# Two-layer modulated block: gated LRU layer, then pooled gating layer, layernorms

A Trainium2 kernel in Tile, and a series of changes to it. Each change is traced through the code, then its result is given.

The kernel first builds per-channel shift and scale values in `mods` from the modulation weights, then forms the modulated inputs `hx` (sequence) and `hcx` (context) as a high and a low `F32R` part. Layer 0 projects them with three-pass matmuls (high·high, high·low, low·high), applies the convolution, gates and scans block by block, and writes the gated result to the DRAM tiles `zd[0]`. `out_proj` multiplies by the output weights, adds the residual and normalises; layer 1 repeats the pattern with box sums in place of the scans. All loads and stores are issued on the SP queue, most staging goes through four `st` slots, and the opening phase runs under a manual schedule of PE, Activation, DVE and SP. Tile derives the semaphores and hands each tile its slot at its first write.

## The inputs

The reference program's inputs, by name, type and shape:

~~~text
x: float32 [1, 1024, 1024]
c: float32 [1, 1024]
ctx: float32 [1, 256, 1024]
c_ctx: float32 [1024]
w_mod: float32 [2, 1024, 3072]
b_mod: float32 [2, 3072]
w_in: float32 [2, 1024, 4096]
w_out: float32 [2, 2048, 1024]
ln_g: float32 [2, 1024]
ln_b: float32 [2, 1024]
conv_w: float32 [1, 4, 2048]
conv_b: float32 [1, 2048]
lru_wa: float32 [1, 2, 16, 128, 128]
lru_ba: float32 [1, 2, 2048]
lru_wx: float32 [1, 2, 16, 128, 128]
lru_bx: float32 [1, 2, 2048]
lru_lam: float32 [1, 2, 2048]
pool_w: float32 [1, 4, 512, 512]
pool_scale: float32 [1, 2048]
~~~

## The kernel

This version passes the check below.

~~~python
from contextlib import ExitStack
import concourse.bass as bass
import concourse.tile as tile
from concourse import mybir
from concourse._compat import with_exitstack
F32 = mybir.dt.float32
F32R = mybir.dt.float32r
AF = mybir.ActivationFunctionType
ALU = mybir.AluOpType
P = 128
D = 1024
T = 1024
TC = 256
TS = TC + T
DI = 2048
KD = D // P
NB = DI // P
ROWS, COLS = 16, 64
PITCH = COLS + 8
ALPHA = float(4 ** 0.25)
LN_EPS = 1e-5
LOG2E = 1.4426950408889634
GROUP_ORDER = (3, 2, 1, 0)
C_CW = 0
C_CB = C_CW + 4 * NB
C_BA = C_CB + NB
C_BX = C_BA + 2 * NB
C_LAM = C_BX + 2 * NB
C_PS = C_LAM + 2 * NB
C_BM = C_PS + NB
C_LG = C_BM + 2 * KD * 2
C_LB = C_LG + KD
C_END = C_LB + KD
@with_exitstack
def hybrid_kernel(ctx: ExitStack, tc: tile.TileContext, xT, ctxT, x, cvec, wm_ss, wm_g, w_in, w_out,
                  lru_w, pool_w, pcol, rows, cons, inv, out):
    nc = tc.nc
    act, dve, pool, pe = nc.scalar, nc.vector, nc.gpsimd, nc.tensor
    cp = ctx.enter_context(tc.tile_pool(name="cp", bufs=1))
    sb = ctx.enter_context(tc.tile_pool(name="sb", bufs=1))
    pp = ctx.enter_context(tc.tile_pool(name="pp", bufs=1, space=bass.MemoryType.PSUM))
    cnt = [0]
    def nm(s):
        cnt[0] += 1
        return f"{s}_{cnt[0]}"
    BUFS = {"h": 5, "ub": 1, "r4": 8, "st": 4, "a": 5, "e": 1, "uc": 2, "zz": 1, "s10": 1}
    WIDTH = {"h": 4096, "ub": 4096, "r4": 1024, "st": 1024, "a": TS, "e": TS, "uc": TS, "zz": 1160, "s10": 2 * TS}
    def slot(tag, name, dt=F32):
        return sb.tile([P, WIDTH[tag]], dt, tag=tag, name=nm(name), bufs=BUFS[tag])
    def ps2(name):
        return pp.tile([P, 1024], F32, tag="ps2", name=nm(name), bufs=3)
    def ps1(name):
        return pp.tile([P, 512], F32, tag="ps1", name=nm(name), bufs=2)
    def f(ap):
        return ap.bitcast(F32)
    def split(hi, lo, src, eng, copy=None):
        (copy or act.copy)(hi, src)
        eng.tensor_tensor(lo, src, f(hi), op=ALU.subtract)
    cs = cp.tile([P, KD, 32], F32, name="cs")
    nc.sync.dma_start(cs, cvec)
    con = cp.tile([P, P + 2], F32, name="con")
    nc.sync.dma_start(con, cons)
    ident, sel = con[:, 0:P], con[:, P:P + 2]
    selb = sel[:, 0:1].to_broadcast([P, P])
    pc = cp.tile([P, C_END], F32, name="pc")
    nc.sync.dma_start(pc, pcol)
    cth = slot("st", "cth")[:, :KD * 32].rearrange("p (k c) -> p k c", k=KD)
    act.activation(cth, cs, AF.Tanh, scale=0.5)
    dve.scalar_tensor_tensor(cth, cth, 1.0, cs, op0=ALU.add, op1=ALU.mult)
    dve.tensor_scalar(cs, cth, 0.5, None, op0=ALU.mult)
    NL = 2 * NB
    sp = cp.tile([P, 2, NL], F32, name="sp")
    tmp = cp.tile([P, D], F32, tag="gt", name="tmp")
    lam = pc[:, C_LAM:C_LAM + NL]
    t0, t1, t2, t3 = (tmp[:, NL * i:NL * i + NL] for i in range(4))
    two = cp.tile([P, 2], F32, name="two")
    dve.memset(two[:, 0:1], 2.0)
    dve.memset(two[:, 1:2], -0.5)
    dve.tensor_scalar(t0, lam, -1.0, None, op0=ALU.mult)
    dve.tensor_tensor(t1, lam, t0, op=ALU.min)
    dve.tensor_scalar(t2, t1, LOG2E, None, op0=ALU.mult)
    pool.tensor_tensor(t1, two[:, 0:1].to_broadcast([P, NL]), t2, op=ALU.pow)
    dve.tensor_scalar(t2, t1, 2.0, None, op0=ALU.add)
    dve.reciprocal(t3, t2)
    dve.tensor_tensor(t2, t1, t3, op=ALU.mult)
    dve.tensor_tensor(t1, t2, t2, op=ALU.mult)
    dve.memset(t3, 2.0 / 21)
    for n in range(19, 0, -2):
        dve.tensor_tensor(t3, t3, t1, op=ALU.mult)
        dve.tensor_scalar(t3, t3, 2.0 / n, None, op0=ALU.add)
    dve.tensor_tensor(t3, t3, t2, op=ALU.mult)
    dve.tensor_scalar(t0, t0, 0.0, None, op0=ALU.max)
    dve.tensor_tensor(t3, t3, t0, op=ALU.add)
    m4sp, p2sp = sp[:, 0, :], sp[:, 1, :]
    dve.tensor_scalar(m4sp, t3, -4.0, None, op0=ALU.mult)
    dve.tensor_scalar(p2sp, t3, 2.0, None, op0=ALU.mult)
    hb_ = pc[:, C_BA:C_BA + 2 * NL].rearrange("p (g n) -> p g n", g=2)
    dve.tensor_scalar(hb_, hb_, 0.5, None, op0=ALU.mult)
    mods = [cp.tile([P, KD, 4], F32, name=f"mods{l}") for l in range(2)]
    def s_tile(n):
        return cp.tile([P, 512], F32, tag="S", name=nm("S"), bufs=1)[:, :n]
    def mod_load(l, k, places=None):
        ws = [places[half] if places else slot("st", "wm") for half in range(2)]
        for half in range(2):
            nc.sync.dma_start(ws[half], wm_ss[l, k, half])
        return ws
    def mod_mv(pv, ws, s=None):
        for half, w in enumerate(ws):
            for j in range(4):
                pe.matmul(pv[32 * j:32 * j + 32, :], cs[:, 4 * half + j, :], w[:, 256 * j:256 * j + 256],
                          start=(half == 0), stop=(half == 1))
        s = s_tile(256) if s is None else s
        dve.tensor_copy(s, pv)
        return s
    def mod_mt(pt, l, k, s):
        for c in range(2):
            pe.matmul(pt[:, 2 * c:2 * c + 2], s[:, P * c:P * c + P], sel, start=True, stop=True)
        o = C_BM + (l * KD + k) * 2
        dve.tensor_scalar(mods[l][:, k, 0:2], pt[:, 0:2], pc[:, o:o + 1], None, op0=ALU.add)
        dve.tensor_scalar(mods[l][:, k, 2:4], pt[:, 2:4], 1.0, pc[:, o + 1:o + 2], op0=ALU.add, op1=ALU.add)
    def gate_tile(l):
        gt = cp.tile([P, D], F32, tag="gt", name=nm("gt"))
        nc.sync.dma_start(gt, rows[4 + l].partition_broadcast(P))
        return gt
    def gate_mv(l, c, pv=None, part=range(4)):
        pv = ps1("gv") if pv is None else pv
        for r2 in part:
            w = slot("st", "wg")
            nc.sync.dma_start(w, wm_g[l, c, r2])
            for rr in range(2):
                r = 2 * r2 + rr
                j = r % 4
                pe.matmul(pv[32 * j:32 * j + 32, :], cs[:, r, :], w[:, 512 * rr:512 * rr + 512],
                          start=(r < 4), stop=(r >= 4))
        if 3 not in part:
            return pv
        s = s_tile(512)
        dve.tensor_copy(s, pv)
        return s
    def gate_bc(gt, c, s):
        pb = ps1("gb")
        pe.matmul(pb, selb, s, start=True, stop=True)
        dve.tensor_tensor(gt[:, 512 * c:512 * c + 512], pb, gt[:, 512 * c:512 * c + 512], op=ALU.add)
    hx = [[slot("h", "hx", F32R).rearrange("p (k t) -> p k t", k=4) for _ in range(2)] for _ in range(2)]
    hcx = slot("h", "hc", F32R).rearrange("p (s k t) -> p s k t", s=2, k=KD)
    def load_raw(k):
        r = slot(("a", "a", "a", "a", "a", "e", "uc", "uc")[k], "raw")
        nc.sync.dma_start(r[:, TC:], xT[k])
        nc.sync.dma_start(r[:, :TC], ctxT[k])
        return r
    def make_h(k, r):
        m = mods[0]
        hi, lo = (hx[k // 4][s][:, k % 4, :] for s in range(2))
        act.activation(hi, r[:, TC:], AF.Identity, bias=m[:, k, 0:1], scale=m[:, k, 2:3])
        act.activation(hcx[:, 0, k, :], r[:, :TC], AF.Identity, bias=m[:, k, 1:2], scale=m[:, k, 3:4])
        dve.tensor_scalar(r[:, TC:], r[:, TC:], m[:, k, 2:3], m[:, k, 0:1], op0=ALU.mult, op1=ALU.add)
        dve.tensor_scalar(r[:, :TC], r[:, :TC], m[:, k, 3:4], m[:, k, 1:2], op0=ALU.mult, op1=ALU.add)
    def make_lo(k, r):
        hi, lo = (hx[k // 4][s][:, k % 4, :] for s in range(2))
        dve.tensor_tensor(lo, r[:, TC:], f(hi), op=ALU.subtract)
        dve.tensor_tensor(hcx[:, 1, k, :], r[:, :TC], f(hcx[:, 0, k, :]), op=ALU.subtract)
    def fetch_w(src, place=None):
        st = (slot("st", "w") if place is None else place)[:, :KD * P]
        nc.sync.dma_start(st, src)
        return st
    def split_w(st, eng):
        hi, lo = slot("r4", "whi", F32R), slot("r4", "wlo", F32R)
        split(hi, lo, st, eng)
        return [w.rearrange("p (k m) -> p k m", m=P) for w in (hi, lo)]
    def load_w(src, eng):
        return split_w(fetch_w(src), eng)
    PASSES = ((0, 0), (0, 1), (1, 0))
    def inproj(w, parts, ks=None, passes=PASSES):
        for k in range(KD) if ks is None else ks:
            for i, (sw, sh) in enumerate(passes):
                for ps, rhs in parts:
                    pe.matmul(ps, w[sw][:, k, :], rhs(sh, k), start=(k == 0 and i == 0),
                              stop=(k == KD - 1 and i == 2))
    def h0x(n):
        return lambda s, k: hx[k // 4][s][:, k % 4, 512 * n:512 * n + 512]
    def h0c(s, k):
        return hcx[:, s, k, :]
    def l0_lw(b):
        st = slot("st", "lw")
        nc.sync.dma_start(st[:, :512], lru_w[b])
        lw = slot("r4", "lw", F32R).rearrange("p (s m) -> p s m", s=2)
        split(lw[:, 0, :], lw[:, 1, :], st[:, :512], dve)
        return lw
    def l0_u(b, w):
        px, pcx = ps2("ux"), ps1("uc")
        inproj(w, [(px[:, :512], h0x(0)), (px[:, 512:], h0x(1)), (pcx[:, :TC], h0c)])
        return l0_uh(b, l0_conv(b, px, pcx))
    def l0_conv(b, px, pcx):
        uc = slot("uc", "uc")
        cw = lambda k: pc[:, C_CW + 4 * b + k:C_CW + 4 * b + k + 1]
        cb = pc[:, C_CB + b:C_CB + b + 1]
        for o, n, ps in ((0, TC, pcx), (TC, T, px)):
            act.activation(uc[:, o:o + n], ps[:, :n], AF.Identity, bias=cb, scale=cw(2))
        for o, n, ps in ((0, TC, pcx), (TC, T, px)):
            for k, d0, s0, m in ((0, 2, 0, n - 2), (1, 1, 0, n - 1), (3, 0, 1, n - 1)):
                dst = uc[:, o + d0:o + d0 + m]
                dve.scalar_tensor_tensor(dst, ps[:, s0:s0 + m], cw(k), dst, op0=ALU.mult, op1=ALU.add)
        return uc
    def l0_uh(b, uc):
        uh = slot("ub", "uh", F32R)[:, :2 * TS].rearrange("p (s t) -> p s t", s=2)
        split(uh[:, 0, :], uh[:, 1, :], uc, pool if b > 0 else dve)
        return uc, uh
    UBK = (2, 3)
    pm = ps2("pm")
    s2 = s_tile(512)
    s10w, ubw, zzw = slot("s10", "wm"), slot("ub", "wm"), slot("zz", "wm")
    wms, raws, fetched, w_first = [], [], [], []
    pu = [ps2("ux") for _ in range(2)]
    pcu = [ps1("uc") for _ in range(2)]
    def first(b, k, *passes):
        for i, (sw, sh) in passes:
            for ps, rhs in ((pu[b][:, :512], h0x(0)), (pu[b][:, 512:], h0x(1)), (pcu[b][:, :TC], h0c)):
                pe.matmul(ps, w_first[b][sw][:, k, :], rhs(sh, k), start=(k == 0 and i == 0), stop=(k == KD - 1 and i == 2))
    P0, P1, P2 = enumerate(((0, 0), (1, 0), (0, 1)))
    ET = mybir.EngineType
    with tc.manual_schedule(engines={ET.PE, ET.Activation, ET.DVE, ET.SP}):
        for k in range(KD):
            wms.append(mod_load(0, k, [ubw[:, 1024 * (2 * (k % 2) + n):][:, :1024] for n in range(2)] if k in UBK else None))
            raws.append(load_raw(k))
            if k < 2:
                fetched.append(fetch_w(w_in[0, k], (zzw, s10w)[k]))
        last_dma = fetch_w(w_in[0, NB], s10w[:, 1024:])
        fetched.append(last_dma)
        sums = [mod_mv(pm[:, :256], wms[0], s2[:, :256])]
        for k in range(KD):
            mod_mt(pm[:, 512 + 4 * k:516 + 4 * k], 0, k, sums[k])
            if k == 0:
                w_first.append(split_w(fetched[0], pool))
            make_h(k, raws[k])
            if k == 0:
                w_first.append(split_w(fetched[1], pool))
            if k:
                first(0, k - 1, P2)
                first(1, k - 1, P0, P1, P2)
            if k + 1 < KD:
                o = 256 * ((k + 1) % 2)
                sums.append(mod_mv(pm[:, o:o + 256], wms[k + 1], s2[:, o:o + 256]))
            make_lo(k, raws[k])
            first(0, k, P0, P1)
        first(1, KD - 1, P0, P1)
        for b in range(2):
            first(b, KD - 1, P2)
        w_first.append(split_w(fetched[2], pool))
        lw_first = l0_lw(0)
        uc_first = [l0_conv(0, pu[0], pcu[0])]
        uh_0 = l0_uh(0, uc_first[0])
        w_2 = load_w(w_in[0, 2], pool)
        uc_first.append(l0_conv(1, pu[1], pcu[1]))
        pg_first = ps2("g")
        inproj(w_first[2], [(pg_first[:, :512], h0x(0)), (pg_first[:, 512:], h0x(1))])
    def wout_tiles(first):
        return [slot("ub" if first == 0 and i else "h", "wo", F32R).rearrange("p (b n) -> p b n", b=4) for i in range(2)]
    def load_wout(wo, l, blk, gt, i, copy=None):
        st = slot("st", "wo")
        nc.sync.dma_start(st, w_out[l, blk])
        dve.tensor_tensor(st, st, gt, op=ALU.mult)
        split(wo[0][:, i, :], wo[1][:, i, :], st, dve, copy)
    zd = [[tc.dram_tile([4, P, T], F32, name=f"z{l}_{q}") for q in range(4)] for l in range(2)]
    x1d = tc.dram_tile([T, D], F32, name="x1")
    def l0_lru(b, uc, uh):
        lw = l0_lw(b) if b else lw_first
        s10 = slot("s10", "s10")
        ad, dd = [], []
        for d in range(2):
            col = d * NB + b
            pr, pi, pcc = ps2("gr"), ps2("gi"), ps1("gc")
            for g, pg in ((0, pr), (1, pi)):
                m0 = (2 * d + g) * P
                parts = [(pg[:, :512], TC), (pg[:, 512:], TC + 512), (pcc[:, TC * g:TC * g + TC], 0)]
                for i, (sw, su) in enumerate(PASSES):
                    for ps, o in parts:
                        n = ps.shape[1]
                        pe.matmul(ps, lw[:, sw, m0:m0 + P], uh[:, su, o:o + n], start=(i == 0), stop=(i == 2))
            a = slot("a", "a")
            it = slot("a" if d == 0 else "e", "it")
            for g, pg, dst in ((0, pr, a), (1, pi, it)):
                act.activation(dst[:, TC:], pg, AF.Tanh, bias=hb_[:, g, col:col + 1], scale=0.5)
                act.activation(dst[:, :TC], pcc[:, TC * g:TC * g + TC], AF.Tanh, bias=hb_[:, g, col:col + 1], scale=0.5)
            act.activation(s10[:, TS * d:TS * d + TS], a, AF.Tanh, bias=p2sp[:, col:col + 1], scale=p2sp[:, col:col + 1])
            act.activation(a, a, AF.Exp, bias=m4sp[:, col:col + 1], scale=m4sp[:, col:col + 1])
            dve.scalar_tensor_tensor(it, it, 1.0, uc, op0=ALU.add, op1=ALU.mult)
            ad.append(a)
            dd.append(it)
        act.activation(s10, s10, AF.Sqrt)
        for d in range(2):
            sq = s10[:, TS * d:TS * d + TS]
            dve.scalar_tensor_tensor(sq, ad[d], 1.0, sq, op0=ALU.add, op1=ALU.mult)
            (pool if d == 0 else dve).tensor_tensor(dd[d], dd[d], sq, op=ALU.mult)
        hf, hb = s10[:, :TS], s10[:, TS:]
        dve.tensor_tensor_scan(hb[:, 0:TC][:, ::-1], ad[1][:, 0:TC][:, ::-1],
                               dd[1][:, 0:TC][:, ::-1], 0.0, op0=ALU.mult, op1=ALU.add)
        dve.tensor_tensor_scan(hb[:, TC:][:, ::-1], ad[1][:, TC:][:, ::-1], dd[1][:, TC:][:, ::-1], hb[:, 0:1],
                               op0=ALU.mult, op1=ALU.add)
        dve.tensor_tensor_scan(hf, ad[0], dd[0], 0.0, op0=ALU.mult, op1=ALU.add)
        y = hf[:, TC:]
        dve.tensor_tensor(y, y, hb[:, TC:], op=ALU.add)
        return y
    def gate_silu(ps, sg):
        act.activation(sg, ps, AF.Tanh, scale=0.5)
        dve.scalar_tensor_tensor(sg, sg, 1.0, ps, op0=ALU.add, op1=ALU.mult)
    def l0_g(w):
        if w is None:
            pg = pg_first
        else:
            pg = ps2("g")
            inproj(w, [(pg[:, :512], h0x(0)), (pg[:, 512:], h0x(1))])
        sg = slot("zz", "sg")[:, :T]
        gate_silu(pg, sg)
        return sg
    gate0 = None
    held = {}
    def later(b, pos):
        nonlocal gate0
        if 2 <= b < 4:
            if pos == 0:
                if b == 2:
                    gate0 = gate_tile(0)
                held["g"] = gate_mv(0, b - 2)
            else:
                gate_bc(gate0, b - 2, held["g"])
        elif 4 <= b < 4 + KD:
            if pos == 0:
                pv = ps1("mv")
                held["m"] = mod_mv(pv[:, :256], mod_load(1, b - 4))
            else:
                mod_mt(ps1("mt"), 1, b - 4, held["m"])
    prev, wu, wg = None, w_2, None
    for b in range(NB + 1):
        if b > 1:
            wg = load_w(w_in[0, NB + b - 1], pool)
        if b < NB:
            cur = l0_u(b, wu) if b > 1 else l0_uh(1, uc_first[1]) if b else uh_0
        if prev is not None:
            if b == 1:
                sg = l0_g(None)
            y = l0_lru(b - 1, *prev)
            if 1 < b < NB - 1:
                wu = load_w(w_in[0, b + 1], dve)
            later(b, 0)
            if b == NB:
                wo0 = wout_tiles(0)
                for i in range(4):
                    load_wout(wo0, 0, i, gate0, i, dve.tensor_copy)
            if b > 1:
                sg = l0_g(wg)
            later(b, 1)
            dve.scalar_tensor_tensor(sg, y, 0.25, sg, op0=ALU.mult, op1=ALU.mult)
            nc.sync.dma_start(zd[0][(b - 1) // 4][(b - 1) % 4], sg)
        prev = cur
    vt = [None] * 8
    VT = ("a", "a", "a", "a", "a", "e", "uc", "uc")
    def load_z(l, q, tp):
        st = slot("st", "zl")
        nc.sync.dma_start(st.rearrange("p (b t) -> p b t", b=4),
                          zd[l][q][:, :, 256 * tp:256 * tp + 256].rearrange("b p t -> p b t"))
        zh, zl = slot("r4", "zh", F32R), slot("r4", "zlo", F32R)
        split(zh, zl, st, dve)
        return [t.rearrange("p (b t) -> p b t", b=4) for t in (zh, zl)]
    def out_proj(l, order, gt, residual, wo, finish):
        steps = [(q, tp) for q in range(4) for tp in range(4)]
        zs = [load_z(l, order[0], 0)]
        for n, (q, tp) in enumerate(steps):
            if tp == 0:
                nxt = wout_tiles(1) if q < 3 else None
            if n + 1 < len(steps):
                zs.append(load_z(l, order[steps[n + 1][0]], steps[n + 1][1]))
            if q < 3:
                load_wout(nxt, l, 4 * order[q + 1] + tp, gt, tp)
            z = zs.pop(0)
            for t in (2 * tp, 2 * tp + 1):
                tt = 128 * (t % 2)
                last = l == 1 and q == 3 and t == 7
                if last:
                    half = [ps1("po") for _ in range(2)]
                else:
                    po = ps2("po")
                    half = [po[:, 512 * n_:512 * n_ + 512] for n_ in range(2)]
                for ns in ((0,), (1,)) if last else ((0, 1),):
                    for i in range(4):
                        for j, (sz, sw) in enumerate(PASSES):
                            for n_ in ns:
                                pe.matmul(half[n_], z[sz][:, i, tt:tt + 128],
                                          wo[sw][:, i, 512 * n_:512 * n_ + 512],
                                          start=(i == 0 and j == 0), stop=(i == 3 and j == 2))
                if q == 0:
                    vt[t] = slot(VT[t], "v")[:, :D]
                    xr = slot("st", "xr")
                    nc.sync.dma_start(xr, residual[128 * t:128 * t + 128, :])
                    dve.scalar_tensor_tensor(vt[t], xr, ALPHA, po, op0=ALU.mult, op1=ALU.add)
                elif last:
                    finish(t, vt[t], half)
                    continue
                else:
                    dve.tensor_tensor(vt[t], po, vt[t], op=ALU.add)
                if q == 3:
                    finish(t, vt[t])
            if tp == 3:
                wo = nxt
    def norm_stats(v):
        st, mv = norm_tiles()
        for c in range(2):
            half_stats(st, v, c)
        return norm_end(st, mv)
    def norm_tiles():
        return (cp.tile([P, 2, 6], F32, tag="bn", name=nm("bn"), bufs=2),
                cp.tile([P, 3], F32, tag="mv", name=nm("mv"), bufs=4))
    def half_stats(st, v, c):
        dve.bn_stats(st[:, c, :], v[:, 512 * c:512 * c + 512])
    def norm_end(st, mv):
        dve.bn_aggr(mv[:, 0:2], st)
        dve.tensor_scalar(mv[:, 1:2], mv[:, 1:2], LN_EPS, None, op0=ALU.add)
        pool.tensor_tensor(mv[:, 1:2], mv[:, 1:2], two[:, 1:2], op=ALU.pow)
        return mv
    gs = cp.tile([P, 2, KD], F32, name="gs")
    m1 = mods[1]
    dve.tensor_tensor(gs[:, 0, :], pc[:, C_LG:C_LG + KD], m1[:, :, 2], op=ALU.mult)
    dve.tensor_tensor(gs[:, 1, :], pc[:, C_LB:C_LB + KD], m1[:, :, 2], op=ALU.mult)
    dve.tensor_tensor(gs[:, 1, :], gs[:, 1, :], m1[:, :, 0], op=ALU.add)
    h1 = [[None, None], [None, None]]
    pend = []
    LAG = 2
    lnrow = [None]
    def load_lnrow(l):
        lnrow[0] = slot("s10", "lnrow")
        nc.sync.dma_start(lnrow[0][:, :D], rows[l].partition_broadcast(P))
        nc.sync.dma_start(lnrow[0][:, D:2 * D], rows[2 + l].partition_broadcast(P))
    def finish0(t, v):
        if t == 0:
            load_lnrow(0)
        hf_ = t // 4
        if t % 4 == 0:
            h1[hf_] = [slot("h", "h1hi", F32R).rearrange("p (k t) -> p k t", k=KD),
                       slot("h" if hf_ == 0 else "ub", "h1lo", F32R).rearrange("p (k t) -> p k t", k=KD)]
        mv = norm_stats(v)
        dve.tensor_scalar(v, v, mv[:, 0:1], mv[:, 1:2], op0=ALU.subtract, op1=ALU.mult)
        pend.append((t, v))
        if t >= LAG:
            finish0b(*pend.pop(0))
    def finish0b(t, v):
        hf_ = t // 4
        pt = [ps1("tr") for _ in range(2)]
        for k in range(KD):
            pe.transpose(pt[k // 4][:, P * (k % 4):P * (k % 4) + P], v[:, P * k:P * k + P], ident)
        raw = slot("zz", "hraw")[:, :D].rearrange("p (k t) -> p k t", k=KD)
        for k in range(KD):
            act.activation(raw[:, k, :], pt[k // 4][:, P * (k % 4):P * (k % 4) + P], AF.Identity, bias=gs[:, 1, k:k + 1], scale=gs[:, 0, k:k + 1])
        tt = 128 * (t % 4)
        hi, lo = (h[:, :, tt:tt + 128] for h in h1[hf_])
        split(hi, lo, raw, dve)
        pool.tensor_tensor(v, v, lnrow[0][:, :D], op=ALU.mult)
        pool.tensor_tensor(v, v, lnrow[0][:, D:2 * D], op=ALU.add)
        nc.sync.dma_start(x1d[128 * t:128 * t + 128, :], v)
    out_proj(0, (0, 1, 2, 3), gate0, x, wo0, finish0)
    def h1x(n):
        return lambda s, k: h1[n][s][:, k, :]
    dhl = [None, None]
    def valid(t, shift=0):
        o, c = (8 + shift, 0) if shift < 0 else (shift, 8)
        return t[:, o:o + ROWS * PITCH].rearrange("p (r c) -> p r c", c=PITCH)[:, :, c:c + COLS]
    def pool_sums(w, u, a, b):
        E = 8 + ROWS * PITCH
        src, dst = u, a
        lo, hi = 0, E
        shifts = {2: (-1, 0), 4: (-1, 1), 8: (-2, 2), 16: (-4, 4)}
        size = 2
        while size <= w:
            l, r = shifts[size]
            if size < w:
                lo, hi = lo - l, hi - r
                dve.tensor_tensor(dst[:, lo:hi], src[:, lo + l:hi + l], src[:, lo + r:hi + r], op=ALU.add)
            else:
                vl, vr = valid(src, l), valid(src, r)
                dve.tensor_tensor(dst[:, :T].rearrange("p (r c) -> p r c", c=COLS), vl, vr, op=ALU.add)
            src, dst = dst, (b if dst is a else a)
            size *= 2
        s, o = src, dst
        row = lambda t, r0, n: t[:, COLS * r0:COLS * (r0 + n)]
        tt = dve.tensor_tensor
        if w == 16:
            s3 = s[:, :T].rearrange("p (r c) -> p r c", c=COLS)
            for j in range(7):
                step = 3 + 2 * j
                new = s3[:, 6 - j:6 - j + step + 1:step, :]
                old = s3[:, 7 - j:7 - j + step - 1:step - 2, :]
                tt(new, new, old, op=ALU.add)
            o3 = o[:, :T].rearrange("p (r c) -> p r c", c=COLS)
            tt(o3[:, 1:8, :], s3[:, 8:15, :], s3[:, 0:1, :].to_broadcast([P, 7, COLS]), op=ALU.add)
            tt(o3[:, 8:16, :], s3[:, 0:8, :], s3[:, 15:16, :].to_broadcast([P, 8, COLS]), op=ALU.add)
            dve.tensor_copy(o3[:, 0, :], s3[:, 0, :])
            return o, s
        tt(row(o, 1, 15), row(s, 0, 15), row(s, 1, 15), op=ALU.add)
        if w == 2:
            dve.tensor_copy(row(o, 0, 1), row(s, 0, 1))
            return o, s
        dve.tensor_copy(row(o, 0, 1), row(s, 0, 1))
        dve.tensor_copy(row(o, 16, 1), row(s, 15, 1))
        s, o = o, s
        if w == 4:
            tt(row(o, 1, 15), row(s, 0, 15), row(s, 2, 15), op=ALU.add)
            dve.tensor_copy(row(o, 0, 1), row(s, 1, 1))
            return o, s
        tt(row(o, 2, 15), row(s, 0, 15), row(s, 2, 15), op=ALU.add)
        dve.tensor_copy(row(o, 0, 2), row(s, 0, 2))
        dve.tensor_copy(row(o, 17, 2), row(s, 15, 2))
        s, o = o, s
        tt(row(o, 1, 15), row(s, 0, 15), row(s, 4, 15), op=ALU.add)
        dve.tensor_copy(row(o, 0, 1), row(s, 3, 1))
        return o, s
    def l1_pool(q, i, pu, invt):
        w = 2 << GROUP_ORDER[q]
        u = slot("uc", "upad")
        pool.memset(u[:, :17 * PITCH].rearrange("p (r c) -> p r c", c=PITCH)[:, :, 0:8], 0.0)
        uv = valid(u)
        act.copy(uv, pu.rearrange("p (r c) -> p r c", c=COLS))
        a, b = slot("e", "pa"), slot("zz", "pb")
        m, _ = pool_sums(w, u, a, b)
        m = m[:, :T]
        dve.tensor_tensor(m, m, invt, op=ALU.mult)
        m3 = m.rearrange("p (r c) -> p r c", c=COLS)
        dve.tensor_tensor(m3, m3, uv, op=ALU.subtract)
        return m
    def l1_d(i, m):
        split(dhl[0][:, i, :], dhl[1][:, i, :], m, pool)
    sgs = [[None] * 4 for _ in range(4)]
    pws = [None] * 4
    def l1_pmm(q):
        grp = GROUP_ORDER[q]
        for j in range(4):
            pz = ps2("pz")
            for k in range(4):
                for i, (sw, sd) in enumerate(PASSES):
                    for n in range(2):
                        pe.matmul(pz[:, 512 * n:512 * n + 512], pws[k][:, sw, P * j:P * j + P],
                                  dhl[sd][:, k, 512 * n:512 * n + 512],
                                  start=(k == 0 and i == 0), stop=(k == 3 and i == 2))
            blk = 4 * grp + j
            sg = sgs[q][j]
            dve.scalar_tensor_tensor(sg, pz, pc[:, C_PS + blk:C_PS + blk + 1], sg, op0=ALU.mult, op1=ALU.mult)
            nc.sync.dma_start(zd[1][grp][j], sg)
    invb = slot("s10", "inv")
    gate1 = None
    dhl = [slot("h", "dhi", F32R).rearrange("p (b t) -> p b t", b=4),
           slot("h", "dlo", F32R).rearrange("p (b t) -> p b t", b=4)]
    def l1_half(w, ps, n):
        inproj(w, [(ps[:, 512 * n:512 * n + 512], h1x(n))])
    def l1_mm(w, ps):
        inproj(w, [(ps[:, 512 * n:512 * n + 512], h1x(n)) for n in range(2)])
    for q in range(4):
        grp = GROUP_ORDER[q]
        io = (q % 2) * TS
        invt = invb[:, io:io + T]
        nc.sync.dma_start(invt, inv[grp].partition_broadcast(P))
        def g_tail(i, pg):
            sg = slot("a", "sg")[:, :T]
            act.activation(sg, pg, AF.Tanh, scale=0.5)
            dve.scalar_tensor_tensor(sg, sg, 1.0, pg, op0=ALU.add, op1=ALU.mult)
            dve.tensor_scalar(sg, sg, 0.5, None, op0=ALU.mult)
            sgs[q][i] = sg
        for i in range(4):
            blk = 4 * grp + i
            if q == 0 and i == 0:
                first = []
                for j, wb in enumerate((blk, NB + blk, blk + 1)):
                    w, ps = load_w(w_in[1, wb], dve), ps2("u1")
                    first.append((w, ps))
                    l1_half(w, ps, 0)
                    if pend:
                        finish0b(*pend.pop(0))
                for w, ps in first:
                    l1_half(w, ps, 1)
                l1_d(i, l1_pool(q, i, first[0][1], invt))
                g_tail(i, first[1][1])
                continue
            if q == 0 and i == 1:
                pu = first[2][1]
            else:
                wu = load_w(w_in[1, blk], dve)
                pu = ps2("u1")
                l1_mm(wu, pu)
            m = l1_pool(q, i, pu, invt)
            if i > 0:
                l1_d(i, m)
            wg = load_w(w_in[1, NB + blk], dve)
            pg = ps2("g1")
            l1_mm(wg, pg)
            g_tail(i, pg)
            if i == 0:
                l1_pmm(q - 1)
                l1_d(0, m)
            if i == 1:
                pws = []
                for k in range(4):
                    st = slot("st", "pw")
                    nc.sync.dma_start(st[:, :512], pool_w[grp, k])
                    pw = slot("r4", "pw", F32R).rearrange("p (s m) -> p s m", s=2)
                    split(pw[:, 0, :], pw[:, 1, :], st[:, :512], dve)
                    pws.append(pw)
            n = 4 * q + i - 5
            if 0 <= n < 10:
                if n == 0:
                    gate1 = gate_tile(1)
                c, part = n // 5, n % 5
                if part < 4:
                    held["g"] = gate_mv(1, c, held["g"] if part else None, (part,))
                else:
                    gate_bc(gate1, c, held["g"])
    wo1 = wout_tiles(1)
    for i in range(4):
        load_wout(wo1, 1, 4 * GROUP_ORDER[0] + i, gate1, i)
    l1_pmm(3)
    late = []
    def finish1(t, v, half=None):
        if t == 0:
            load_lnrow(1)
        gam, bet = lnrow[0][:, :D], lnrow[0][:, D:2 * D]
        rows_ = out[128 * t:128 * t + 128, :]
        def scale_shift(c0, c1, mv):
            dve.scalar_tensor_tensor(v[:, c0:c1], v[:, c0:c1], mv[:, 1:2], bet[:, c0:c1], op0=ALU.mult, op1=ALU.add)
        def centre(c0, c1, mv):
            dve.scalar_tensor_tensor(v[:, c0:c1], v[:, c0:c1], mv[:, 0:1], gam[:, c0:c1], op0=ALU.subtract, op1=ALU.mult)
        def on_pool(c0, c1):
            pool.tensor_tensor(v[:, c0:c1], v[:, c0:c1], gam[:, c0:c1], op=ALU.mult)
            pool.tensor_tensor(v[:, c0:c1], v[:, c0:c1], bet[:, c0:c1], op=ALU.add)
        def normalise(c0, c1, mv):
            dve.scalar_tensor_tensor(mv[:, 2:3], mv[:, 0:1], -1.0, mv[:, 1:2], op0=ALU.mult, op1=ALU.mult)
            act.activation(v[:, c0:c1], v[:, c0:c1], AF.Identity, bias=mv[:, 2:3], scale=mv[:, 1:2])
        def rest(mv, c):
            centre(0, c, mv)
            normalise(c, D, mv)
            scale_shift(0, c, mv)
            nc.sync.dma_start(rows_[:, :c], v[:, :c])
            on_pool(c, D)
            nc.sync.dma_start(rows_[:, c:], v[:, c:])
        if t < 6:
            rest(norm_stats(v), 512)
        elif t == 6:
            mv = norm_stats(v)
            late.append(lambda: rest(mv, 640))
        else:
            st, mv = norm_tiles()
            with tc.manual_schedule(engines={ET.DVE}):
                for c in range(2):
                    w = v[:, 512 * c:512 * c + 512]
                    dve.tensor_tensor(w, half[c], w, op=ALU.add)
                    half_stats(st, v, c)
                    if c == 0:
                        late.pop()()
                norm_end(st, mv)
                centre(0, D, mv)
                for c in range(2):
                    scale_shift(512 * c, 512 * c + 512, mv)
                    nc.sync.dma_start(rows_[:, 512 * c:512 * c + 512], v[:, 512 * c:512 * c + 512])
    out_proj(1, GROUP_ORDER, gate1, x1d, wo1, finish1)
def _inv_counts(np):
    def cnt(n, w):
        t = np.arange(n)
        return (np.clip(t + w // 2, 0, n) - np.clip(t - w // 2, 0, n)).astype(np.float64)
    return np.stack([(1.0 / np.outer(cnt(ROWS, w), cnt(COLS, w))).reshape(-1) for w in (2, 4, 8, 16)]).astype(np.float32)
def kernel(**inputs):
    import numpy as np
    import concourse.bacc as bacc
    from concourse.bass_utils import run_bass_kernel_spmd
    i = {k: np.asarray(v) for k, v in inputs.items()}
    col = lambda a: np.asarray(a).reshape(-1, P).T
    cvec = np.zeros((P, KD, 32), np.float32)
    cvec[:, :, 0] = col(i["c"][0])
    cvec[:, :, 1] = col(i["c_ctx"])
    wm = i["w_mod"].reshape(2, KD, P, 3, KD, P)
    wm_ss = wm[:, :, :, 0:2].transpose(0, 4, 2, 1, 3, 5)
    wm_ss = wm_ss.reshape(2, KD, P, 2, 4 * 256).transpose(0, 1, 3, 2, 4)
    wm_g = i["w_mod"][:, :, 2 * D:].reshape(2, 4, 2, P, 2, 512).transpose(0, 4, 1, 3, 2, 5).reshape(2, 2, 4, P, 1024)
    w_in = i["w_in"].reshape(2, KD, P, 2 * NB, P).transpose(0, 3, 2, 1, 4).reshape(2, 2 * NB, P, KD * P)
    w_out = i["w_out"].reshape(2, NB, P, D)
    lru = np.stack([i["lru_wa"][0, 0], i["lru_wx"][0, 0], i["lru_wa"][0, 1], i["lru_wx"][0, 1]], axis=2).reshape(NB, P, 4 * P)
    cw = i["conv_w"][0].reshape(4, NB, P).transpose(2, 1, 0).reshape(P, 4 * NB)
    bm = i["b_mod"].reshape(2, 3, KD, P)
    pcol = np.concatenate([cw, col(i["conv_b"][0]), col(i["lru_ba"][0].reshape(-1)), col(i["lru_bx"][0].reshape(-1)),
                           col(i["lru_lam"][0].reshape(-1)), col(i["pool_scale"][0]),
                           bm[:, 0:2].transpose(3, 0, 2, 1).reshape(P, -1), col(i["ln_g"][0]), col(i["ln_b"][0])], axis=1)
    assert pcol.shape == (P, C_END)
    rows = np.concatenate([i["ln_g"], i["ln_b"], i["b_mod"][:, 2 * D:]], axis=0)
    cons = np.zeros((P, P + 2), np.float32)
    cons[:, :P] = np.eye(P)
    cons[0::32, P] = 1.0
    cons[1::32, P + 1] = 1.0
    arrs = dict(xT=i["x"][0].T.reshape(KD, P, T), ctxT=i["ctx"][0].T.reshape(KD, P, TC), x=i["x"][0], cvec=cvec, wm_ss=wm_ss,
                wm_g=wm_g, w_in=w_in, w_out=w_out, lru_w=lru, pool_w=i["pool_w"][0].reshape(4, 4, P, 512), pcol=pcol,
                rows=rows, cons=cons, inv=_inv_counts(np))
    nc = bacc.Bacc("TRN2", target_bir_lowering=False, num_devices=1)
    arrays, args = {}, []
    for n, a in arrs.items():
        a = np.ascontiguousarray(a, dtype=np.float32)
        arrays[f"in_{n}_dram"] = a
        args.append(nc.dram_tensor(f"in_{n}_dram", a.shape, F32, kind="ExternalInput").ap())
    args.append(nc.dram_tensor("out_0_dram", (T, D), F32, kind="ExternalOutput").ap())
    with tile.TileContext(nc, schedule_with_timeline_sim=True) as tc:
        hybrid_kernel(tc, *args)
    r = run_bass_kernel_spmd(nc, [arrays], core_ids=[0])
    return r.results[0]["out_0_dram"].reshape(1, T, D)
~~~

## The check

Each version is built for the chip and then run in the instruction-level simulator with its race detector on. The run must end, and the outputs must be finite and agree with the reference within bounds. A version can fail by a data race (a PSUM bank conflict among them), a semaphore race, a deadlock, NaN or inf, wrong values, a read of memory that it has not written, or a refusal by the build. The simulator fills memory that was never written with NaN and refuses most reads of bytes that still belong to an earlier tile. Tile gives a tile its slot at its first write; tiles of one tag take their slots in the order in which the code first writes them, while other ready work may be reordered; a deadlock over slots is found when the kernel is built.

## Change 1, to the kernel above

~~~diff
--- before.py
+++ after.py
@@ -39,6 +39,7 @@
     cp = ctx.enter_context(tc.tile_pool(name="cp", bufs=1))
     sb = ctx.enter_context(tc.tile_pool(name="sb", bufs=1))
     pp = ctx.enter_context(tc.tile_pool(name="pp", bufs=1, space=bass.MemoryType.PSUM))
+    ET = mybir.EngineType
     cnt = [0]
     def nm(s):
         cnt[0] += 1
@@ -56,15 +57,22 @@
     def split(hi, lo, src, eng, copy=None):
         (copy or act.copy)(hi, src)
         eng.tensor_tensor(lo, src, f(hi), op=ALU.subtract)
+    def mod_load(l, k, places=None):
+        ws = [places[half] if places else slot("st", "wm") for half in range(2)]
+        for half in range(2):
+            nc.sync.dma_start(ws[half], wm_ss[l, k, half])
+        return ws
     cs = cp.tile([P, KD, 32], F32, name="cs")
-    nc.sync.dma_start(cs, cvec)
     con = cp.tile([P, P + 2], F32, name="con")
-    nc.sync.dma_start(con, cons)
+    pc = cp.tile([P, C_END], F32, name="pc")
     ident, sel = con[:, 0:P], con[:, P:P + 2]
     selb = sel[:, 0:1].to_broadcast([P, P])
-    pc = cp.tile([P, C_END], F32, name="pc")
-    nc.sync.dma_start(pc, pcol)
-    cth = slot("st", "cth")[:, :KD * 32].rearrange("p (k c) -> p k c", k=KD)
+    with tc.manual_schedule(engines={ET.SP}):
+        nc.sync.dma_start(cs, cvec)
+        cth = slot("st", "cth")[:, :KD * 32].rearrange("p (k c) -> p k c", k=KD)
+        wms = [mod_load(0, 0)]
+        nc.sync.dma_start(con, cons)
+        nc.sync.dma_start(pc, pcol)
     act.activation(cth, cs, AF.Tanh, scale=0.5)
     dve.scalar_tensor_tensor(cth, cth, 1.0, cs, op0=ALU.add, op1=ALU.mult)
     dve.tensor_scalar(cs, cth, 0.5, None, op0=ALU.mult)
@@ -158,14 +166,15 @@
     def make_lo(k, r):
         hi, lo = (hx[k // 4][s][:, k % 4, :] for s in range(2))
         dve.tensor_tensor(lo, r[:, TC:], f(hi), op=ALU.subtract)
+    def make_lo_ctx(k, r):
         dve.tensor_tensor(hcx[:, 1, k, :], r[:, :TC], f(hcx[:, 0, k, :]), op=ALU.subtract)
     def fetch_w(src, place=None):
         st = (slot("st", "w") if place is None else place)[:, :KD * P]
         nc.sync.dma_start(st, src)
         return st
-    def split_w(st, eng):
+    def split_w(st, eng, copy=None):
         hi, lo = slot("r4", "whi", F32R), slot("r4", "wlo", F32R)
-        split(hi, lo, st, eng)
+        split(hi, lo, st, eng, copy)
         return [w.rearrange("p (k m) -> p k m", m=P) for w in (hi, lo)]
     def load_w(src, eng):
         return split_w(fetch_w(src), eng)
@@ -209,7 +218,7 @@
     pm = ps2("pm")
     s2 = s_tile(512)
     s10w, ubw, zzw = slot("s10", "wm"), slot("ub", "wm"), slot("zz", "wm")
-    wms, raws, fetched, w_first = [], [], [], []
+    raws, fetched, w_first = [], [], []
     pu = [ps2("ux") for _ in range(2)]
     pcu = [ps1("uc") for _ in range(2)]
     def first(b, k, *passes):
@@ -217,10 +226,10 @@
             for ps, rhs in ((pu[b][:, :512], h0x(0)), (pu[b][:, 512:], h0x(1)), (pcu[b][:, :TC], h0c)):
                 pe.matmul(ps, w_first[b][sw][:, k, :], rhs(sh, k), start=(k == 0 and i == 0), stop=(k == KD - 1 and i == 2))
     P0, P1, P2 = enumerate(((0, 0), (1, 0), (0, 1)))
-    ET = mybir.EngineType
     with tc.manual_schedule(engines={ET.PE, ET.Activation, ET.DVE, ET.SP}):
         for k in range(KD):
-            wms.append(mod_load(0, k, [ubw[:, 1024 * (2 * (k % 2) + n):][:, :1024] for n in range(2)] if k in UBK else None))
+            if k:
+                wms.append(mod_load(0, k, [ubw[:, 1024 * (2 * (k % 2) + n):][:, :1024] for n in range(2)] if k in UBK else None))
             raws.append(load_raw(k))
             if k < 2:
                 fetched.append(fetch_w(w_in[0, k], (zzw, s10w)[k]))
@@ -241,6 +250,7 @@
                 o = 256 * ((k + 1) % 2)
                 sums.append(mod_mv(pm[:, o:o + 256], wms[k + 1], s2[:, o:o + 256]))
             make_lo(k, raws[k])
+            make_lo_ctx(k, raws[k])
             first(0, k, P0, P1)
         first(1, KD - 1, P0, P1)
         for b in range(2):
@@ -640,7 +650,7 @@
             rest(norm_stats(v), 512)
         elif t == 6:
             mv = norm_stats(v)
-            late.append(lambda: rest(mv, 640))
+            late.append(lambda: rest(mv, 512))
         else:
             st, mv = norm_tiles()
             with tc.manual_schedule(engines={ET.DVE}):
~~~

The change adds a second definition of `mod_load` and moves the `k` = 0 modulation load up beside the `cvec`, `cons` and `pcol` loads under a manual SP order, splits `make_lo` into two functions, and alters one column split in `finish1`. Two things are to be checked: whether the four `st` slots free in the order the SP queue needs, and whether `hcx[:, 1, k, :]` is written before pass `P2` reads it.

By first write the `st` tiles are: two for block 0, `cth` (written by `act.activation`, after those DMAs), two for `k` = 1, then two each for `k` = 4 to 7; blocks 2 and 3 go to `ubw`. The fifth tile, the second half of `k` = 1, needs the slot of `cth`, whose three operations need only `cs`. Block 4 waits for the `mod_mv` of `wms[0]`, PE's first work. Block 5 waits for that of block 1 (iteration 0), block 6 for block 4 (iteration 3), block 7 for block 5 (iteration 4). Those iterations use only loads queued earlier on SP, so no circle closes. `if k:` keeps `wms[k]` equal to block `k`.

`make_lo_ctx(k, raws[k])` follows `make_lo` in all eight trips and writes `hcx[:, 1, k, :]`. `P2` is pass (0, 1); its readers of slice `k - 1` stand in iteration `k`, and slice 7 is read after the loop, so Tile sees each write before its reader.

`rest(mv, 512)` covers columns 0–511 and 512–1023, the whole row.

Verdict: it passes the check.

Result: the version passed the check.

## Change 2, on top of change 1

This one passes the check and is taken as given; later changes start from it.

~~~diff
--- before.py
+++ after.py
@@ -107,11 +107,6 @@
     mods = [cp.tile([P, KD, 4], F32, name=f"mods{l}") for l in range(2)]
     def s_tile(n):
         return cp.tile([P, 512], F32, tag="S", name=nm("S"), bufs=1)[:, :n]
-    def mod_load(l, k, places=None):
-        ws = [places[half] if places else slot("st", "wm") for half in range(2)]
-        for half in range(2):
-            nc.sync.dma_start(ws[half], wm_ss[l, k, half])
-        return ws
     def mod_mv(pv, ws, s=None):
         for half, w in enumerate(ws):
             for j in range(4):
~~~

## Change 3, on top of change 2

~~~diff
--- before.py
+++ after.py
@@ -245,7 +245,6 @@
                 o = 256 * ((k + 1) % 2)
                 sums.append(mod_mv(pm[:, o:o + 256], wms[k + 1], s2[:, o:o + 256]))
             make_lo(k, raws[k])
-            make_lo_ctx(k, raws[k])
             first(0, k, P0, P1)
         first(1, KD - 1, P0, P1)
         for b in range(2):
~~~

The change removes the call `make_lo_ctx(k, raws[k])` from the main loop of the four-engine manual schedule. Two things are to be checked: whether every `hcx[:, 1, k, :]` is still written before `first` and `inproj` read it through `h0c`, and whether the first write of each `hx` low part still precedes its readers in pass `P2`.

Two functions of this version name `hcx` as a destination: `make_h`, which writes `hcx[:, 0, k, :]`, and `make_lo_ctx`, which writes `hcx[:, 1, k, :]`. The deleted line was the only call of `make_lo_ctx`; the `def` stays and never runs. All eight 256-column slices of the low half are left without a writer, while `make_h` gives the tile its slot and fills the high half.

The reader is `h0c(s, k)` with `s` = 1. `P2` unpacks to `(2, (0, 1))`, so `sh` is 1. Iteration 0 calls `first` only as `first(0, k, P0, P1)`, both passes with `sh` = 0. Iteration 1 issues `first(0, k - 1, P2)`, and its third matmul, into `pcu[0][:, :TC]`, streams `hcx[:, 1, 0, :]`. Those bytes were never written, and the read is refused there; `inproj` would read them too, but later.

The `hx` low part has its writer: `make_lo` runs in iteration `k`, before `P2` reads slice `k` in the next iteration or, for slice 7, after the loop. On a chip the context projection would take in whatever those columns held before.

Verdict: it reads memory that it has not written, or goes out of bounds.

Result: the version read memory that it had not written, or went out of bounds.

~~~text
RuntimeError: Attempt to read data for sbuf tensor hc_8_127 (id: 21) accessed memory that's uninitialized
~~~

## Change 4, on top of change 2

~~~diff
--- before.py
+++ after.py
@@ -221,10 +221,10 @@
             for ps, rhs in ((pu[b][:, :512], h0x(0)), (pu[b][:, 512:], h0x(1)), (pcu[b][:, :TC], h0c)):
                 pe.matmul(ps, w_first[b][sw][:, k, :], rhs(sh, k), start=(k == 0 and i == 0), stop=(k == KD - 1 and i == 2))
     P0, P1, P2 = enumerate(((0, 0), (1, 0), (0, 1)))
+    ET = mybir.EngineType
     with tc.manual_schedule(engines={ET.PE, ET.Activation, ET.DVE, ET.SP}):
         for k in range(KD):
-            if k:
-                wms.append(mod_load(0, k, [ubw[:, 1024 * (2 * (k % 2) + n):][:, :1024] for n in range(2)] if k in UBK else None))
+            wms.append(mod_load(0, k, [ubw[:, 1024 * (2 * (k % 2) + n):][:, :1024] for n in range(2)] if k in UBK else None))
             raws.append(load_raw(k))
             if k < 2:
                 fetched.append(fetch_w(w_in[0, k], (zzw, s10w)[k]))
~~~

The change drops the `if k:` guard, so the loop calls `mod_load` for `k` = 0 as well, and defines `ET` again before the schedule. Two things are to be checked: whether `wms[k]` holds the weights of block `k` when `mod_mv` reads it for `mod_mt`, and whether the `st` slots are released in the order in which the SP queue asks for them.

`wms` is created near the top as `wms = [mod_load(0, 0)]`, so it already has one entry when the loop starts. The loop now appends for `k` = 0 to 7 as well, which makes nine entries: `wms[0]` and `wms[1]` both hold block 0, `wms[2]` holds block 1, and `wms[8]` holds block 7. `sums` takes `wms[0]` and then `wms[k + 1]` for `k` up to 6, so `sums[k]` comes from block `k - 1` for `k` = 1 to 7, and `wms[8]` is never read. `mod_mt` adds the bias of block `k` to that sum and stores it in `mods[0][:, k, :]`.

On the slots, the second block 0 pair takes the fourth `st` slot and that of `cth`. Block 1 then waits for `mod_mv` of `wms[0]`, block 4 for `wms[1]`, block 5 for `wms[2]`, block 6 for `wms[5]` and block 7 for `wms[6]`. Each needs only loads queued earlier on SP, so the run ends. The second `ET` is the same value.

`make_h` therefore scales and shifts channels 128–1023 with the preceding block's modulation sums, and the output is wrong.

Verdict: it gives wrong values.

Result: the version gave wrong values.

~~~text
output 0 (1, 1024, 1024): relative error 4.082e-01 (under 2e-2 is asked for); farthest at (0, 643, 204): -0.3935818672180176 for 4.7577595710754395
~~~
